# A change to a kernel

A Trainium2 kernel in raw Bass. Each change is traced through the code before it is run; then its result is given, and at the end why.

## The inputs

From the reference program:

~~~python
D_MODEL = 1024
BATCH = 1
SEQ = 256
DEPTH = 1
N_MIXERS = 2
RMS_EPS = 1e-6
GN_EPS = 1e-6
NEG_INF = -1e30
NSA_HEADS = 16
NSA_HEAD_DIM = 64
NSA_KV_GROUPS = 4
NSA_Q_PER_GROUP = NSA_HEADS // NSA_KV_GROUPS
NSA_WIDTH = NSA_HEADS * NSA_HEAD_DIM
NSA_KV_WIDTH = NSA_KV_GROUPS * NSA_HEAD_DIM
CMP_BLOCK = 32
CMP_STRIDE = 16
CMP_HIDDEN = 256
SLC_BLOCK = 64
SLC_TOPN = 16
SLC_Q_BLOCK = 32
WIN_SIZE = 512
WIN_Q_BLOCK = 128
FORCED_SCORE = 1e3
NSA_PROJ = NSA_WIDTH + 6 * NSA_KV_WIDTH + 3 * NSA_HEADS + 3 * NSA_WIDTH
REL_BUCKETS = 32
REL_MAX_DIST = 128
RET_HEADS = 4
RET_QK_DIM = 256
RET_V_DIM = 512
RET_QK_WIDTH = RET_HEADS * RET_QK_DIM
RET_WIDTH = RET_HEADS * RET_V_DIM
RET_CHUNK = 128
ROPE_BASE = 10000.0
RET_PROJ = 2 * RET_QK_WIDTH + 2 * RET_WIDTH
DEPTH_2 = 2
D_MIX = D_MODEL
SB_WIDTH = D_MIX // 2
CONV_WIDTH = D_MIX - SB_WIDTH
SB_HEAD_DIM = 64
SB_HEADS = SB_WIDTH // SB_HEAD_DIM
CONV_K = 3
Q_BLOCK = 128
D_FF = 7 * D_MODEL // 2
N_EXPERTS = 8
TOP_K = 2
def setup_inputs(seed=0):
    out = dict(first_inputs(seed))
    for name, value in second_inputs(seed + 1).items():
        if name != "x":
            out[name + "_2"] = value
    return out
def setup_inputs(seed=0):
    import zlib
    import numpy as np
    out = dict(_drawn_inputs(seed))
    spreads = {}
    factors = {'q_norm_g_2': 5.585,
     'k_norm_g_2': 4.736,
     'conv_b_2': 3.216,
     'attn_out_g_2': 2.892,
     'ple_norm_g_2': 81.075,
     'conv_out_g_2': 3.533,
     'ffn_norm_g_2': 4.069}
    for name, (base, spread) in spreads.items():
        noise = np.random.default_rng([zlib.crc32(name.encode()), seed]).standard_normal(out[name].shape)
        drawn = base * np.exp(spread * noise) if base else spread * noise
        out[name] = __import__('jax').numpy.asarray(drawn.astype(out[name].dtype))
    for name, factor in factors.items():
        out[name] = (out[name] * factor).astype(out[name].dtype)
    return out
~~~

## The kernel

This version passes the check below. Parts that the changes do not touch are left out, as marked.

~~~python
from contextlib import ExitStack
import numpy as np
import concourse.bass as bass
from concourse import mybir
F32 = mybir.dt.float32
F32R = mybir.dt.float32r
I32 = mybir.dt.int32
ALU = mybir.AluOpType
ACT = mybir.ActivationFunctionType
AX = mybir.AxisListType.X
P = 128
S = 256
NT = S // P
D = 1024
KD = D // P
NB = 512
KU = 4
# ... lines 18 to 28 left out
FF = 3584
NFB = FF // NB
NE = 8
EPS = 1e-6
RAW = 6
SPL = 3
AHEAD = SPL - 1
UNITS_ROUND = 2 * NFB * 2 + FF // (KU * P) * 2
BLOCKS_ROUND = 2 * NFB
def weight_units(w):
    def block(m, c0, n=NB, kt=KD):
        return [(m, k, min(KU, kt - k), c0, n) for k in range(0, kt, KU)]
# ... lines 41 to 64 left out
    before = nsa + mix(0) + ffn(w["d1"], w["d3"], w["d2"]) + ple(0) + mix(1)
    return before, ffn(w["m1"], w["m3"], w["m2"]), ple(1)
def first_unit_of():
    at, out = 0, {}
# ... lines 69 to 75 left out
def build(nc, t, out):
    U = first_unit_of()
# ... lines 78 to 87 left out
    for name, n, units in (("kv_c", 1, 2), ("q", 2, 2), ("kv_s", 1, 2), ("kv_w", 1, 2), ("gate", 1, 1),
                           ("cmp", 2, 2), ("z", 6, 2), ("nsa_out", 2, 2), ("in0", 6, 2), ("o0", 2, 2),
                           ("ffn0", BLOCKS_ROUND, 2), ("in1", 6, 2), ("o1", 2, 2), ("ffn1", BLOCKS_ROUND, 2)):
# ... lines 91 to 104 left out
    before, per_round, after = weight_units(weights)
    assert len(before) == U["ffn1"] and len(per_round) == UNITS_ROUND
    with ExitStack() as ctx:
        def sb(name, shape, dt=F32, scope=ctx):
            return scope.enter_context(nc.sbuf_tensor(name, shape, dt))
        raw = sb("raw", [P, RAW, KU * NB])
        whi = sb("whi", [P, SPL, KU * NB], F32R)
        wlo = sb("wlo", [P, SPL, KU * NB], F32R)
        h = sb("h", [P, NT, D])
        tok = sb("tok", [P, NT, D])
        xh = sb("xh", [P, KD, S], F32R)
        xl = sb("xl", [P, KD, S], F32R)
# ... lines 117 to 186 left out
        with ExitStack() as ff:
# ... lines 188 to 193 left out
            with ExitStack() as a:
# ... lines 195 to 198 left out
                xgh = sb("xgh", [P, KD, P], F32R, scope=a)
                xgl = sb("xgl", [P, KD, P], F32R, scope=a)
# ... lines 201 to 216 left out
        ps = ctx.enter_context(nc.psum_tensor("ps", [P, 8, NB], F32))
        bias_dram = nc.dram_tensor("bias_scratch", [NH, P, LREV], F32, kind="Internal").ap()
        per = {}
        def sem(name, each_round=0):
# ... lines 221 to 227 stand in the diff
        act_step, dve_step = sem("act_step"), sem("dve_step")
        pick_done = sem("pick_done", 1)
        pick_turned = sem("pick_turned", 1)
# ... lines 231 to 325 left out
        class Prog:
            def __init__(self):
                self.r, self.n, self.split, self.post = None, 0, 0, False
            def at(self, semaphore, n):
                k = per[semaphore.name]
# ... lines 331 to 345 stand in the diff
        ctx.enter_context(ld)
        block_ = ctx.enter_context(nc.Block())
        @block_.sync
        def _(sp):
            g = Prog()
            sp.dma_start(h[:], t["x"][0].rearrange("(t p) d -> p t d", p=P)).then_inc(x_loaded, 16)
            def load(u, unit, e=None):
# ... lines 353 to 359 stand in the diff
                    src = m[bass.ds(e, 1), k0 * P:(k0 + nk) * P, c0:c0 + n].rearrange("a (k p) n -> p (a k) n", p=P)
                sp.dma_start(raw[:, s, 0:nk * n].rearrange("p (k n) -> p k n", k=nk), src)\
                    .then_inc(unit_loaded[s], 16)
            for u, unit in enumerate(before):
                load(u, unit)
            with sp.Fori(0, NE) as r:
                g.r = r
                for j, unit in enumerate(per_round):
                    load(U["ffn1"] + j, unit, r)
            g.r = None
            sp.wait_ge(rounds_known, 1)
            rounds = sp.value_load(nround[0:1, 0:1], min_val=NE, max_val=2 * NE)
            with sp.If(rounds > NE):
                with sp.Fori(NE, 2 * NE) as r:
                    g.r = r
                    for j, unit in enumerate(per_round):
                        load(U["ffn1"] + j, unit, r - NE)
            g.r = rounds
            for j, unit in enumerate(after):
                load(U["ple1"] + j, unit)
            for j in range(2):
                sp.wait_ge(h_half, 3 + j)
                c = slice(j * NB, (j + 1) * NB)
                sp.dma_start(out[0][:, c].rearrange("(t p) d -> p t d", p=P), h[:, :, c])\
                    .then_inc(stored, 16)
            sp.wait_ge(stored, 32)
# ... lines 386 to 427 left out
        def _(act):
# ... lines 429 to 433 left out
            AC = nc.scalar.activation
            def split_to(u):
                while g.split <= u:
# ... lines 437 to 445 stand in the diff
                    ins = AC(tok[:, i, :], h[:, i, :], ACT.Square, accum_out=st[:, i:i + 1])
                step(ins)
                AC(st[:, 2:4], st[:, 0:2], ACT.Sqrt, scale=1.0 / D, bias=epst[:, 0:1])\
                    .then_inc(root_done, 1)
            def turned_high(k):
# ... lines 451 to 453 left out
                for j in range(KD):
                    ins = AC(xh[:, j, :], ps[:, 4 + j // 2, (j % 2) * S:(j % 2 + 1) * S], ACT.Copy,
                             scale=gains[:, k, j:j + 1])
                ins.then_inc(xh_done, 1)
            def both(b):
                return ps[:, pair(b):pair(b) + 2, :]
# ... lines 460 to 466 stand in the diff
            act.wait_ge(x_loaded, 16)
            act.wait_ge(eps_set, 1)
            norm(0)
            split_to(1)
# ... lines 471 to 477 stand in the diff
            ins.then_inc(banks_free[b % 2], 1)
            for i in range(2):
                split_to(U["q"] + 2 * i + 3)
                evac(B["q"] + i, tok[:, :, i * NB:(i + 1) * NB])
            act.wait_ge(windows_done, 1)
            AC(xwh[:], xw[:], ACT.Copy).then_inc(window_high, 1)
# ... lines 484 to 490 stand in the diff
                           ACT.Copy)
                AC(vs[:, i, :, :], ps[:, pair(b):pair(b) + 2, NG * DH:NB], ACT.Copy).then_inc(banks_free[b % 2], 1)
                if i == 0:
                    act.wait_ge(q_turned, 1)
                    AC(flat(qT[:]), flat(ps[:, 4:8, :]), ACT.Copy).then_inc(qT_done, 1)
            split_to(U["gate"] + 2)
            b = B["gate"]
            evac(b, gate[:], ps[:, pair(b):pair(b) + 2, 0:3 * NH], ACT.Sigmoid)
            act.wait_ge(k_turned, 1)
            AC(kT[:].rearrange("p a g n -> p (a g n)"), flat(ps[:, 4:8, :]), ACT.Copy).then_inc(kT_done, 1)
            for kv in range(2):
                split_to(U["cmp"] + 2 * kv + 3)
                b = B["cmp"] + kv
                evac(b, hc[:, kv, :], ps[0:NG * NC_, pair(b), 0:HC], ACT.Silu)
            act.wait_ge(cmp_logits, 1)
            AC(lc[:], lc[:], ACT.Exp, scale=SC).then_inc(cmp_exp, 1)
            def att(i):
# ... lines 508 to 510 left out
                nk = (T + 1) * P
                act.wait_ge(logits_done, i + 1)
                for r in range(RG):
                    ins = AC(sg[:, i % 2, r, 0:nk], sg[:, i % 2, r, 0:nk], ACT.Exp, scale=SC,
                             bias=ast_[:, i, 1, r:r + 1], accum_out=ast_[:, i, 2, r:r + 1])
                ins.then_inc(exp_done, 1)
            for kind, i in NSA_ORDER:
                if kind == "a":
                    att(i)
# ... lines 520 to 526 stand in the diff
                else:
                    split_to(U["z"] + i + AHEAD)
            act.wait_ge(y_turned, 1)
            AC(xh[:].rearrange("p k n -> p (k n)"), ps[:, 4:8, :].rearrange("p b n -> p (b n)"), ACT.Copy)\
# ... lines 531 to 536 left out
            for i in range(NT):
                ins = AC(ob[:, i, :], tok[:, i, :], ACT.Square, accum_out=st[:, 4 + i:5 + i])
            step(ins)
            AC(st[:, 6:8], st[:, 4:6], ACT.Sqrt, scale=1.0 / D, bias=epst[:, 0:1]).then_inc(post_root, 1)
            def ffn(nt, ub, bb, fb, high, first_extra=None, last_extra=None):
                def turn(f):
                    act.wait_ge(hidden_turned, g.at(hidden_turned, fb + f + 1))
                    src = ps[:, 4:6, :].rearrange("p t (k n) -> p k t n", k=KU) if nt == 2 else \
                        ps[:, 6 + f % 2, :].rearrange("p (k n) -> p k n", k=KU)
                    dst = high[:, f * KU:(f + 1) * KU, :]
                    if nt == 2:
                        dst = dst.rearrange("p k (t n) -> p k t n", t=NT)
                    AC(dst, src, ACT.Copy).then_inc(hidden_high, 1)
# ... lines 550 to 556 stand in the diff
                        turn(f - 1)
                    elif first_extra:
                        first_extra()
                    split_to(ub + 4 * f + 3 + AHEAD)
                if nt == 1:
# ... lines 562 to 566 left out
                split_to(ub + UNITS_ROUND - 1 + AHEAD)
            def mix(i):
# ... lines 569 to 571 left out
                for j in range(2):
# ... lines 573 to 575 left out
                    AC(qk_ss[:, j], qk_ss[:, j], ACT.Sqrt, scale=1.0 / DH, bias=epst[:, 0:1])\
# ... lines 577 to 583 left out
                for hb in range(2):
# ... lines 585 to 588 left out
                    step(AC(spa[:], ps[:, 4:8, 0:3 * P], ACT.Abs))
                    step(AC(spa[:], spa[:], ACT.Exp, scale=-1.0))
                    AC(spa[:], spa[:], ACT.Ln, bias=ones[:, 0:1]).then_inc(ln_done, 1)
# ... lines 592 to 594 left out
                    AC(wT[:], ps[:, 4:8, 0:3 * P], ACT.Exp).then_inc(stick_exp, 1)
                b = B[f"oT{i}"]
                act.wait_ge(pv_done, 2 * i + 2)
                AC(flat(mixT[:, 0:4, :]), flat(both(b)), ACT.Copy).then_inc(banks_free[b % 2], 1)
                act.wait_ge(banks_free[b % 2], g.freed(b))
                act.wait_ge(banks_free[(ib + 5) % 2], g.freed(ib + 5))
                AC(mixs[:], mixT[:], ACT.Square).then_inc(mix_squares, 1)
                act.wait_ge(mix_sums, i + 1)
                AC(rn[:], ps[:, 4:6, 0:S], ACT.Sqrt, scale=1.0 / NB, bias=epst[:, 0:1])\
                    .then_inc(mix_root, 1)
                act.wait_ge(mix_normed, i + 1)
                AC(xh[:], mixT[:], ACT.Copy).then_inc(mixh_done, 1)
# ... lines 607 to 610 left out
            def ple(i):
# ... lines 612 to 615 left out
                AC(flat(ptTh[:]), ps[:, 4, :], ACT.Copy).then_inc(ph_done, 1)
# ... lines 617 to 636 left out
            split_to(U["ffn1"] + 1)
            turned_high(5)
            act.wait_ge(router_loaded, 16)
            AC(rwh[:], rw[:], ACT.Copy).then_inc(router_high, 1)
            AC(xnh[:], tok[:], ACT.Copy).then_inc(xn_high, 1)
            act.wait_ge(logit_shift, 1)
            AC(gw[:], gw[:], ACT.Exp).then_inc(gate_exp, 1)
            def split_gathered(n):
                act.wait_ge(gathered, g.at(gathered, n + 1))
                for j in range(KD):
                    ins = AC(xgh[:, j, :], ps[:, 6 + j // 4, (j % 4) * P:(j % 4 + 1) * P], ACT.Copy,
# ... lines 648 to 652 left out
            with act.Fori(0, rounds) as r:
                g.r = r
                def copy_pick():
                    act.wait_ge(pick_turned, g.at(pick_turned, 1))
# ... lines 657 to 663 stand in the diff
            g.split = U["ffn1"] + 2
            g.post = True
            act.wait_ge(round_done, g.at(round_done, 1))
# ... lines 667 to 669 left out
        def _(dve):
# ... lines 671 to 674 left out
                dve.wait_ge(dve_step, g.n)
            V = nc.vector
            def split_to(u):
# ... lines 678 to 687 stand in the diff
                step(V.reciprocal(st[:, 8:10], st[:, 2:4]))
                for i in range(NT):
                    ins = V.tensor_scalar(tok[:, i, :], h[:, i, :], st[:, 8 + i:9 + i], None, ALU.mult)
                ins.then_inc(h_normed, 1)
            def turned_low(k):
                dve.wait_ge(xh_done, k + 1)
                for j in range(KD):
                    ins = V.scalar_tensor_tensor(out=xl[:, j, :], in0=ps[:, 4 + j // 2, (j % 2) * S:(j % 2 + 1) * S],
                                                 scalar=gains[:, k, j:j + 1], in1=xh[:, j, :].bitcast(F32),
                                                 op0=ALU.mult, op1=ALU.subtract)
# ... lines 698 to 711 left out
            for kv in range(2):
                for s in range(2):
                    q = slice(s * DH, (s + 1) * DH)
                    src = ps[q, 4 + 2 * kv:6 + 2 * kv, :].rearrange("p b n -> p (b n)")
                    src = src.rearrange("p (g c m s) -> p s m g c", g=NG, m=CS // 2, s=2)
                    for half in range(2):
                        ins = V.tensor_tensor(
                            xw[q, 0:XW].rearrange("p (v m g c) -> p v m g c", v=2, m=CB // 2, g=NG)[:, kv, 8 * half:8 * half + 8],
                            src[:, s, :, :, half:half + NC_],
                            pos2[q, kv, 8 * half:8 * half + 8].unsqueeze(2).unsqueeze(3)
# ... lines 722 to 724 left out
            V.tensor_tensor(xwl[:], xw[:], xwh[:].bitcast(F32), ALU.subtract).then_inc(window_low, 1)
# ... lines 726 to 730 left out
            for half in range(2):
                for j in range(2):
                    ins = V.tensor_copy(
                        hcR[:, half, j, :].rearrange("p (g r c) -> p g r c", g=2, r=RG),
                        hcT[:, 1, j, 2 * half * NC_:(2 * half + 2) * NC_].rearrange("p (g c) -> p g c", g=2)
# ... lines 736 to 739 left out
            for half in range(2):
                ins = V.tensor_tensor(
                    vcb[:, half], ps[0:8 * NC_, 6, half * DH:(half + 1) * DH].unsqueeze(1)
# ... lines 743 to 755 left out
            V.tensor_tensor(lcv, lcv, cst[:, 0, :].unsqueeze(2).broadcast_to([P, NT * NH, NC_]), ALU.subtract)\
# ... lines 757 to 777 left out
            def att(i):
                if i < 16:
                    T, half = (i // 2) % 2, (i // 4) % 2
                    grp = 2 * half + i % 2
                    nk = (T + 1) * P
# ... lines 783 to 785 left out
                    for r in range(RG):
                        hh = grp * RG + r
                        bank = 4 + 2 * (i % 2) + r % 2
# ... lines 789 to 803 left out
                if i >= 2 and (i - 2) % 2:
                    k = i - 2
                    T, half, br = (k // 2) % 2, (k // 4) % 2, k // 8
                    dve.wait_ge(pv_step, k + 1)
                    dve.wait_ge(exp_done, k + 1)
                    for s in (1, 0):
                        ins = V.reciprocal(grow[:, T, half * 8 + 4 * (1 - s):half * 8 + 4 * (1 - s) + 4],
                                           ast_[:, k - s, 2, :])
                    step(ins)
                    gs = grow[:, T, half * 8:half * 8 + 8]
                    step(V.tensor_tensor(gs, gs, gate[:, T, (br + 1) * NH + half * 8:(br + 1) * NH + half * 8 + 8],
                                           ALU.mult))
                    V.tensor_tensor(
                        ob[:, T, half * NB:(half + 1) * NB].rearrange("p (h d) -> p h d", d=DH),
                        ps[:, 2 + (k // 2) % 2, :].rearrange("p (h d) -> p h d", d=DH),
                        gs.unsqueeze(2).broadcast_to([P, 8, DH]), ALU.mult).then_inc(o_evac, 1)
            for kind, i in NSA_ORDER:
# ... lines 821 to 824 left out
                if i % 2:
                    n = i // 2
                    br, half = n // 2, n % 2
                    dve.wait_ge(z_done, n + 1)
                    dve.wait_ge(o_evac, max(1, 2 * (n - 1) + 1))
                    c = slice(half * NB, (half + 1) * NB)
# ... lines 831 to 837 left out
            V.tensor_tensor(xl[:].rearrange("p k n -> p (k n)"), ps[:, 4:8, :].rearrange("p b n -> p (b n)"),
                            xh[:].rearrange("p k n -> p (k n)").bitcast(F32), ALU.subtract)\
# ... lines 840 to 849 left out
            def ffn(nt, ub, bb, fb, high, low, extra=None, late=None):
                def turn(f):
                    dve.wait_ge(hidden_high, g.at(hidden_high, fb + f + 1))
                    src = ps[:, 4:6, :].rearrange("p t (k n) -> p k t n", k=KU) if nt == 2 else \
                        ps[:, 6 + f % 2, :].rearrange("p (k n) -> p k n", k=KU)
                    hi, lo = high[:, f * KU:(f + 1) * KU, :], low[:, f * KU:(f + 1) * KU, :]
                    if nt == 2:
                        for T in range(NT):
                            ins = V.tensor_tensor(lo[:, :, T * P:(T + 1) * P], src[:, :, T, :],
                                                  hi[:, :, T * P:(T + 1) * P].bitcast(F32), ALU.subtract)
                    else:
                        ins = V.tensor_tensor(lo, src, hi.bitcast(F32), ALU.subtract)
                    ins.then_inc(hidden_low, 1)
# ... lines 863 to 869 stand in the diff
                    V.tensor_tensor(ht[:, 0:nt, :], gt[:, 0:nt, :], ps[:, pair(b):pair(b) + nt, :], ALU.mult).then_inc(banks_free[b % 2], 1)
                    if f < NFB - 1:
                        split_to(ub + 4 * (f + 1) + 1 + AHEAD)
                        turn(f)
                if nt == 1:
# ... lines 875 to 879 left out
                split_to(ub + UNITS_ROUND - 1 + AHEAD)
                if late:
                    late()
            def mix(i):
# ... lines 884 to 904 left out
                V.tensor_scalar(qkT[:, 1].rearrange("p k n -> p (k n)"), ps[:, 6:8, :].rearrange("p b n -> p (b n)"),
                                qkg[:, i, 1:2], None, ALU.mult).then_inc(qkT_done, 1)
# ... lines 907 to 913 stand in the diff
                dve.wait_ge(banks_free[b % 2], g.freed(b))
                for j in range(4):
# ... lines 916 to 918 left out
                for k in (1, 2):
                    for j in range(4):
                        ins = V.scalar_tensor_tensor(out=cv[:, j, :], in0=cu[:, j, k:k + S],
                                                     scalar=convw[:, i, j, k:k + 1], in1=cv[:, j, :],
                                                     op0=ALU.mult, op1=ALU.add)
# ... lines 924 to 930 stand in the diff
                for hb in range(2):
                    n = 2 * i + hb
# ... lines 933 to 948 left out
                dve.wait_ge(mixh_done, i + 1)
                V.tensor_tensor(xl[:], mixT[:], xh[:].bitcast(F32), ALU.subtract).then_inc(mixl_done, 1)
# ... lines 951 to 957 stand in the diff
                ub, bb = U[f"ple{i}"], B[f"ple{i}"]
                split_to(ub + 1)
                turned_low(3 * i + 3)
                dve.wait_ge(ph_done, i + 1)
                V.tensor_tensor(ptTl[:].rearrange("p k n -> p (k n)"), ps[:, 4, :],
                                ptTh[:].rearrange("p k n -> p (k n)").bitcast(F32), ALU.subtract)\
# ... lines 964 to 968 left out
                else:
                    split_to(ub + 5)
# ... lines 971 to 977 stand in the diff
                    dve.wait_ge(banks_free[b % 2], g.freed(b))
                    c = slice(j * NB, (j + 1) * NB)
# ... lines 980 to 982 left out
            mix(0)
            norm(2)
# ... lines 985 to 991 stand in the diff
            norm(3)
            ple(0)
# ... lines 994 to 996 left out
            split_to(U["ffn1"] + 1)
            turned_low(5)
            dve.wait_ge(router_high, 1)
            V.tensor_tensor(rwl[:], rw[:], rwh[:].bitcast(F32), ALU.subtract).then_inc(router_low, 1)
            dve.wait_ge(xn_high, 1)
            V.tensor_tensor(xnl[:], tok[:], xnh[:].bitcast(F32), ALU.subtract).then_inc(xn_low, 1)
# ... lines 1003 to 1019 left out
            for T in range(NT):
                ins = V.tensor_scalar(gw[:, T], lg[:, T], st[:, 12 + T:13 + T], None, ALU.subtract)
# ... lines 1022 to 1034 left out
            step(V.tensor_scalar(slot[:, :, 0:NE], slot[:, :, 0:NE], 1.0, None, ALU.subtract))
            V.tensor_scalar(slot[:, :, NE:2 * NE], slot[:, :, 0:NE], float(P), None, ALU.subtract)
# ... lines 1037 to 1040 left out
            def make_pick(col, n):
                if n:
                    dve.wait_ge(pick_turned, g.at(pick_turned, n))
# ... lines 1044 to 1046 left out
            def split_gathered(n):
                dve.wait_ge(gather_high, g.at(gather_high, n + 1))
                for j in range(KD):
                    ins = V.scalar_tensor_tensor(
                        out=xgl[:, j, :], in0=ps[:, 6 + j // 4, (j % 4) * P:(j % 4 + 1) * P],
                        scalar=gains[:, 5, j:j + 1], in1=xgh[:, j, :].bitcast(F32), op0=ALU.mult,
                        op1=ALU.subtract)
                ins.then_inc(gather_low, 1)
            dve.wait_ge(rounds_known, 1)
            make_pick(slice(0, 1), 0)
# ... lines 1057 to 1059 left out
            with dve.Fori(0, rounds) as r:
# ... lines 1061 to 1065 left out
                ffn(1, U["ffn1"], B["ffn1"], NFB, mTh, mTl, extra=next_tokens)
                dve.wait_ge(y_high, g.at(y_high, 1))
                V.tensor_tensor(yl[:], ps[:, 4:6, :].rearrange("p b n -> p (b n)"), yh[:].bitcast(F32),
                                ALU.subtract).then_inc(y_low, 1)
                dve.wait_ge(scatter_done, g.at(scatter_done, 1))
# ... lines 1071 to 1076 left out
                dve.wait_ge(round_done, g.at(round_done, 2))
            g.r = rounds
            g.split = U["ffn1"] + 2
            g.post = True
# ... lines 1081 to 1083 left out
        def _(pe):
            g = Prog()
            mm = nc.tensor.matmul
            def turn(dst, src, idn=None):
                return nc.tensor.transpose(dst, src, ident if idn is None else idn)
            def split_view(u, nk, n):
# ... lines 1090 to 1111 stand in the diff
                for i in range(nu):
                    products(u + i, min(ku, kt - i * ku), n, hi, lo, i * ku, outs, i == 0, i == nu - 1)
            def start_block(b):
# ... lines 1115 to 1117 left out
            def turn_h(k, src=None):
                src = tok if src is None else src
                for j in range(KD):
# ... lines 1121 to 1130 left out
            mm(ps[0:NH, 0, 0:LREV], tabx[:], oh[:, 512:512 + LREV], start=True, stop=True)\
                .then_inc(tab_product, 1)
            for T in range(NT):
                for c in range(NC_):
                    i0 = 256 + P * T - CS * c - (CB - 1)
                    o = (T * NC_ + c) * NH
                    ins = mm(ps[:, 1, o:o + NH], oh[:, i0:i0 + P], tabx[:], start=True, stop=True)
# ... lines 1138 to 1142 left out
            X = (tile_of(xh), tile_of(xl))
            block(U["kv_c"], B["kv_c"], *X)
            block(U["q"], B["q"], *X)
# ... lines 1146 to 1151 left out
            block(U["q"] + 2, B["q"] + 1, *X)
            block(U["kv_s"], B["kv_s"], *X)
# ... lines 1154 to 1157 left out
            block(U["kv_w"], B["kv_w"], *X)
            block(U["gate"], B["gate"], *X, n=3 * NH, units=KD)
# ... lines 1160 to 1169 left out
            for kv in range(2):
                def window(x, kv=kv):
                    return lambda k, T: x[:, (kv * CB // 2 + k) * NG * NC_:(kv * CB // 2 + k) * NG * NC_ + P]
                block(U["cmp"] + 2 * kv, B["cmp"] + kv, window(xwh), window(xwl), kt=CB // 2, n=HC, nt=1, units=8)
# ... lines 1174 to 1212 left out
            def att(i):
                if i >= 2:
                    k = i - 2
                    T, half, br = (k // 2) % 2, (k // 4) % 2, k // 8
# ... lines 1217 to 1227 left out
                if i < 16:
                    T, half, br = (i // 2) % 2, (i // 4) % 2, i // 8
                    grp = 2 * half + i % 2
                    nk = (T + 1) * P
# ... lines 1232 to 1251 left out
            for kind, i in NSA_ORDER:
# ... lines 1253 to 1258 left out
                products(U["z"] + i, KU, NB, *X, (i % 2) * KU, zouts, i % 2 == 0, i % 2 == 1)
# ... lines 1260 to 1263 left out
            for i in range(2):
                b = B["nsa_out"] + i
                outs = [ps[:, pair(b) + T, :] for T in range(NT)]
                for k in range(2):
                    products(U["nsa_out"] + 2 * i + k, KU, NB, *X, k * KU, outs, k == 0, k == 1)
            def ffn(nt, ub, bb, fb, x, hx, acc, first_extra=None, extra=None):
                def turn_hidden(f):
                    pe.wait_ge(banks_free[(bb + 2 * f + 1) % 2], g.freed(bb + 2 * f + 1))
                    if nt == 2:
                        if f:
                            pe.wait_ge(hidden_low, g.at(hidden_low, f))
                        for T in range(NT):
                            for k in range(KU):
                                ins = turn(ps[:, 4 + T, k * P:(k + 1) * P], ht[:, T, k * P:(k + 1) * P])
                    else:
                        if f >= 2:
                            pe.wait_ge(hidden_low, g.at(hidden_low, fb + f - 1))
                        elif f == 0:
                            pe.wait_ge(pick_copied, g.at(pick_copied, 1))
                        for k in range(KU):
                            ins = turn(ps[:, 6 + f % 2, k * P:(k + 1) * P], ht[:, 0, k * P:(k + 1) * P])
                    ins.then_inc(hidden_turned, 1)
                for f in range(NFB):
                    block(ub + 4 * f, bb + 2 * f, *x, nt=nt)
# ... lines 1288 to 1291 left out
                    block(ub + 4 * f + 2, bb + 2 * f + 1, *x, nt=nt)
                u = ub + 4 * NFB
                nk = FF // P
                if nt == 2:
                    turn_hidden(NFB - 1)
                    pe.wait_ge(hidden_low, g.at(hidden_low, NFB))
                for k0 in range(0, nk, KU):
                    if nt == 1:
                        if k0 == 0:
                            pe.wait_ge(hidden_low, g.at(hidden_low, fb + NFB - 1))
                        if k0 == KU:
                            turn_hidden(NFB - 1)
                        if k0 == 3 * KU and extra:
                            extra()
                        if k0 == nk - KU:
                            pe.wait_ge(hidden_low, g.at(hidden_low, fb + NFB))
                    for half in range(2):
                        products(u, KU, NB, *hx, k0, [ps[:, acc(T, half), :] for T in range(nt)], k0 == 0,
                                 k0 == nk - KU)
                        u += 1
            def mix(i):
# ... lines 1313 to 1315 left out
                for j in range(3):
                    block(iu + 2 * j, ib + j, *X)
# ... lines 1318 to 1324 left out
                def block_T(j):
                    b = ib + j
                    start_block(b)
# ... lines 1328 to 1345 stand in the diff
                    for a in range(4):
                        hh = hb * 4 + a
                        q = slice((hh % 2) * DH, (hh % 2 + 1) * DH)
                        mm(ps[:, 4 + a, 0:S], qkT[q, 1, hh // 2, 0:P], qkT[q, 0, hh // 2, :], start=True,
                           stop=False, skip_group_check=True)
                        ins = mm(ps[:, 4 + a, S:S + P], qkT[q, 1, hh // 2, P:S], qkT[q, 0, hh // 2, P:S],
                                 start=False, stop=False, skip_group_check=True)
                    ins.then_inc(z_scores, 1)
                def stick(hb):
                    pe.wait_ge(sp_done, 2 * i + hb + 1)
                    for a in range(4):
                        for o, w_, x in (((0, S), ntri, (0, S)), ((S, S + P), ntri, (S, S + P)),
                                         ((P, S), nones, (S, S + P)), ):
                            mm(ps[:, 4 + a, o[0]:o[1]], w_, spb[:, a, x[0]:x[1]], start=False, stop=False,
                               skip_group_check=True)
                        for c in (0, S):
                            ins = mm(ps[:, 4 + a, c:c + P], ident, negm, start=False, stop=c == S,
                                     skip_group_check=True)
                    ins.then_inc(stick_done, 1)
                def pv(hb):
# ... lines 1366 to 1369 left out
                    for a in range(4):
                        hh = hb * 4 + a
                        q = slice((hh % 2) * DH, (hh % 2 + 1) * DH)
                        o = ps[q, pair(b) + hh // 4, ((hh // 2) % 2) * S:((hh // 2) % 2 + 1) * S]
                        mm(o, v2[:, 0, hh * DH:(hh + 1) * DH], wT[:, a, 0:S], start=True, stop=False,
                           skip_group_check=True)
                        ins = mm(o[:, P:S], v2[:, 1, hh * DH:(hh + 1) * DH], wT[:, a, S:S + P], start=False,
                                 stop=True, skip_group_check=True)
# ... lines 1378 to 1389 left out
                for half in range(2):
                    for j in range(4):
                        ins = mm(ps[:, 4 + half, 0:S], ones, mixs[:, half * 4 + j, :], start=j == 0, stop=j == 3)
                ins.then_inc(mix_sums, 1)
                pe.wait_ge(mixl_done, i + 1)
                for j in range(2):
                    block(U[f"o{i}"] + 2 * j, B[f"o{i}"] + j, *X)
            def ple(i):
# ... lines 1398 to 1406 left out
                for j in range(2):
                    block(ub + 2 * j, bb + j, *X)
                for j in range(2):
                    block(ub + 4 + j, bb + 2 + j, tile_of(ptTh), tile_of(ptTl), kt=2)
# ... lines 1411 to 1419 left out
            pe.wait_ge(banks_free[(B["o1"]) % 2], g.freed(B["o1"]))
            pe.wait_ge(banks_free[(B["o1"] + 1) % 2], g.freed(B["o1"] + 1))
# ... lines 1422 to 1434 left out
            mm(ps[:, 1, 2 * NE:3 * NE], ones, sel[:, 1, :], start=False, stop=True).then_inc(slots_counted, 1)
            def gather(n):
                pe.wait_ge(pick_done, g.at(pick_done, n + 1))
                if n:
                    pe.wait_ge(hidden_low, g.at(hidden_low, 2 * NFB))
# ... lines 1440 to 1453 left out
            with pe.Fori(0, rounds) as r:
                g.r = r
                pe.wait_ge(gather_low, g.at(gather_low, 1))
                def turn_pick():
                    pe.wait_ge(round_done, g.at(round_done, 1))
# ... lines 1459 to 1462 left out
                pe.wait_ge(y_low, g.at(y_low, 1))
                pe.wait_ge(gather_low, g.at(gather_low, 2))
# ... lines 1465 to 1517 left out
~~~

## The check

Each version is built for the chip and then run in the instruction-level simulator with its race detector on. The run must end, and the outputs must be finite and agree with the reference within bounds. A version can fail by a data race, a semaphore race, a deadlock, NaN or inf, wrong values, a read of memory that it has not written, or a refusal by the build. The simulator fills memory that was never written with NaN and refuses most reads of bytes that still belong to an earlier tile.

## Change 1, to the kernel above

~~~diff
--- before.py
+++ after.py
@@ -221,7 +221,7 @@
             per[name] = each_round
             return ctx.enter_context(nc.semaphore(name))
         unit_loaded = [sem(f"unit_loaded{s}", 16 * UNITS_ROUND // RAW) for s in range(RAW)]
-        high_done, low_done, unit_used = (sem(n, UNITS_ROUND) for n in ("high_done", "low_done", "unit_used"))
+        high_done, low_done, half_used = (sem(n, 2 * UNITS_ROUND) for n in ("high_done", "low_done", "half_used"))
         banks_free = [sem(f"banks_free{i}", BLOCKS_ROUND // 2) for i in range(2)]
         hidden_turned, hidden_high, hidden_low = (
             sem(n, NFB) for n in ("hidden_turned", "hidden_high", "hidden_low"))
@@ -331,15 +331,15 @@
                 return n if self.r is None or not k else self.r * k + n
             def through(self, b):
                 end = block_end[b] if not (self.post and b >= B["ple1"]) else U["ple1"] + ple_end[b - B["ple1"]]
-                return self.at(unit_used, end)
+                return self.at(half_used, 2 * end)
             def freed(self, b):
                 count = len([x for x in range(b % 2, b + 1, 2) if x not in z_blocks])
                 return self.at(banks_free[b % 2], count)
         def pair(b):
             return 2 * (b % 2)
         def unit_columns(v, post):
-            if v >= U["ffn1"] and not post:
-                return KU * NB
+            if (v >= U["ffn1"]) != post:
+                return KU * NB if v >= U["o1"] else before[v][2] * before[v][4]
             _, _, nk, _, n = after[v - U["ffn1"]] if post else before[v]
             return nk * n
         ld = nc.allow_non_contiguous_dma("small gains and constants")
@@ -353,7 +353,7 @@
                 m, k0, nk, c0, n = unit
                 s = u % RAW
                 if u >= RAW:
-                    sp.wait_ge(low_done, g.at(low_done, u - RAW + 1))
+                    sp.wait_ge(low_done, g.at(low_done, 2 * (u - RAW + 1)))
                 if e is None:
                     src = m[k0 * P:(k0 + nk) * P, c0:c0 + n].rearrange("(k p) n -> p k n", p=P)
                 else:
@@ -437,9 +437,12 @@
                     v = g.split
                     n = unit_columns(v, g.post)
                     act.wait_ge(unit_loaded[v % RAW], g.at(unit_loaded[v % RAW], 16 * (v // RAW + 1)))
-                    if v >= SPL:
-                        act.wait_ge(unit_used, g.at(unit_used, v - SPL + 1))
-                    AC(whi[:, v % SPL, 0:n], raw[:, v % RAW, 0:n], ACT.Copy).then_inc(high_done, 1)
+                    for half in range(2):
+                        if v >= SPL:
+                            last = half if unit_columns(v - SPL, g.post) == n else 1
+                            act.wait_ge(half_used, g.at(half_used, 2 * (v - SPL) + last + 1))
+                        c = slice(half * n // 2, (half + 1) * n // 2)
+                        AC(whi[:, v % SPL, c], raw[:, v % RAW, c], ACT.Copy).then_inc(high_done, 1)
                     g.split += 1
             def norm(k):
                 for i in range(NT):
@@ -460,7 +463,7 @@
             def flat(x):
                 return x.rearrange("p a n -> p (a n)")
             def evac(b, dst, src=None, func=ACT.Copy):
-                act.wait_ge(unit_used, g.through(b))
+                act.wait_ge(half_used, g.through(b))
                 AC(dst, both(b) if src is None else src, func).then_inc(banks_free[b % 2], 1)
             act.wait_ge(tab_product, 1)
             AC(revb[:], ps[0:NH, 0, 0:LREV], ACT.Copy).then_inc(rev_ready, 1)
@@ -471,7 +474,7 @@
             turned_high(0)
             split_to(U["q"] + 1)
             b = B["kv_c"]
-            act.wait_ge(unit_used, g.through(b))
+            act.wait_ge(half_used, g.through(b))
             for T in range(NT):
                 for s in range(2):
                     ins = AC(kc2[:, T, :, s, :], ps[:, pair(b) + T, :].rearrange("p (g d) -> p g d", d=DH), ACT.Copy)
@@ -484,7 +487,7 @@
             for i in range(2):
                 split_to(U["kv_s"] + 2 * i + 3)
                 b = B["kv_s"] + i
-                act.wait_ge(unit_used, g.through(b))
+                act.wait_ge(half_used, g.through(b))
                 for T in range(NT):
                     for s in range(2):
                         AC(kd[:, i, T, :, s, :], ps[:, pair(b) + T, 0:NG * DH].rearrange("p (g d) -> p g d", d=DH),
@@ -520,7 +523,7 @@
                 elif i % 2:
                     b = B["z"] + i // 2
                     split_to(U["z"] + i + AHEAD)
-                    act.wait_ge(unit_used, g.through(b))
+                    act.wait_ge(half_used, g.through(b))
                     if i // 2:
                         act.wait_ge(z_used, i // 2)
                     AC(zt[:], ps[:, 0:2, :], ACT.Silu).then_inc(z_done, 1)
@@ -550,7 +553,7 @@
                 for f in range(NFB):
                     b = bb + 2 * f
                     split_to(ub + 4 * f + 1 + AHEAD)
-                    act.wait_ge(unit_used, g.through(b))
+                    act.wait_ge(half_used, g.through(b))
                     act.wait_ge(banks_free[(b - 1) % 2], g.freed(b - 1))
                     AC(gt[:, 0:nt, :], ps[:, pair(b):pair(b) + nt, :], ACT.Silu).then_inc(banks_free[b % 2], 1)
                     if f:
@@ -657,7 +660,7 @@
                     AC(pickT[:], ps[:, 6, 0:2 * P].rearrange("p (t n) -> p t n", t=NT), ACT.Copy)\
                         .then_inc(pick_copied, 1)
                 ffn(1, U["ffn1"], B["ffn1"], NFB, mTh, copy_pick, lambda: split_gathered(1))
-                act.wait_ge(unit_used, g.at(unit_used, U["ffn1"] + UNITS_ROUND))
+                act.wait_ge(half_used, g.at(half_used, 2 * (U["ffn1"] + UNITS_ROUND)))
                 AC(yh[:], ps[:, 4:6, :].rearrange("p b n -> p (b n)"), ACT.Copy).then_inc(y_high, 1)
                 assert g.split == U["ffn1"] + UNITS_ROUND + 2
             g.r = rounds
@@ -678,10 +681,11 @@
                 while g.split <= u:
                     v = g.split
                     n = unit_columns(v, g.post)
-                    dve.wait_ge(high_done, g.at(high_done, v + 1))
-                    V.tensor_tensor(wlo[:, v % SPL, 0:n], raw[:, v % RAW, 0:n],
-                                    whi[:, v % SPL, 0:n].bitcast(F32), ALU.subtract)\
-                        .then_inc(low_done, 1)
+                    for half in range(2):
+                        dve.wait_ge(high_done, g.at(high_done, 2 * v + half + 1))
+                        c = slice(half * n // 2, (half + 1) * n // 2)
+                        V.tensor_tensor(wlo[:, v % SPL, c], raw[:, v % RAW, c], whi[:, v % SPL, c].bitcast(F32),
+                                        ALU.subtract).then_inc(low_done, 1)
                     g.split += 1
             def norm(k):
                 dve.wait_ge(root_done, k + 1)
@@ -863,7 +867,7 @@
                 for f in range(NFB):
                     b = bb + 2 * f + 1
                     split_to(ub + 4 * f + 3 + AHEAD)
-                    dve.wait_ge(unit_used, g.through(b))
+                    dve.wait_ge(half_used, g.through(b))
                     dve.wait_ge(banks_free[(b - 1) % 2], g.freed(b - 1))
                     if fb + f:
                         dve.wait_ge(hidden_turned, g.at(hidden_turned, fb + f))
@@ -907,7 +911,7 @@
                 split_to(iu + 9 + AHEAD)
                 b = ib + 4
                 dve.wait_ge(banks_free[(ib + 3) % 2], g.freed(ib + 3))
-                dve.wait_ge(unit_used, g.through(b))
+                dve.wait_ge(half_used, g.through(b))
                 V.tensor_tensor(cu[:, :, 2:S + 2],
                                 ps[:, pair(b):pair(b) + 2, :].rearrange("p b (k n) -> p (b k) n", n=S),
                                 uT[:], ALU.mult).then_inc(banks_free[b % 2], 1)
@@ -924,7 +928,7 @@
                     step(ins)
                 split_to(iu + 11 + AHEAD)
                 b = ib + 5
-                dve.wait_ge(unit_used, g.through(b))
+                dve.wait_ge(half_used, g.through(b))
                 V.tensor_tensor(mixT[:, 4:8, :],
                                 ps[:, pair(b):pair(b) + 2, :].rearrange("p b (k n) -> p (b k) n", n=S),
                                 cv[:], ALU.mult).then_inc(banks_free[b % 2], 1)
@@ -951,7 +955,7 @@
                 for j in range(2):
                     split_to(U[f"o{i}"] + 2 * j + 1 + AHEAD)
                     b = B[f"o{i}"] + j
-                    dve.wait_ge(unit_used, g.through(b))
+                    dve.wait_ge(half_used, g.through(b))
                     c = slice(j * NB, (j + 1) * NB)
                     V.tensor_tensor(h[:, :, c], h[:, :, c], ps[:, pair(b):pair(b) + 2, :], ALU.add).then_inc(banks_free[b % 2], 1)
             def ple(i):
@@ -971,7 +975,7 @@
                 for j in range(2):
                     b = bb + 2 + j
                     dve.wait_ge(banks_free[(b - 2) % 2], g.freed(b - 2))
-                    dve.wait_ge(unit_used, g.through(b))
+                    dve.wait_ge(half_used, g.through(b))
                     if i or j:
                         dve.wait_ge(h_half, 2 * i + j)
                     V.tensor_tensor(pm[:], ps[:, pair(b):pair(b) + 2, :], pg[:, j], ALU.mult).then_inc(banks_free[b % 2], 1)
@@ -985,7 +989,7 @@
             split_to(U["ffn0"] + 1)
             turned_low(2)
             def add_dense():
-                dve.wait_ge(unit_used, g.at(unit_used, U["ple0"]))
+                dve.wait_ge(half_used, g.at(half_used, 2 * U["ple0"]))
                 V.tensor_tensor(h[:], h[:], ps[:, 4:8, :].rearrange("p (t b) n -> p t (b n)", t=NT), ALU.add)\
                     .then_inc(dense_added, 1)
             ffn(2, U["ffn0"], B["ffn0"], 0, hTh, hTl, late=add_dense)
@@ -1090,22 +1094,25 @@
                 s = u % SPL
                 return (whi[:, s, 0:nk * n].rearrange("p (k n) -> p k n", k=nk),
                         wlo[:, s, 0:nk * n].rearrange("p (k n) -> p k n", k=nk))
-            def products(u, nk, n, hi, lo, k0, outs, first, last, only=True, final=True):
+            def products(u, nk, n, hi, lo, k0, outs, first, last):
                 wh, wl = split_view(u, nk, n)
-                pe.wait_ge(low_done, g.at(low_done, u + 1))
-                for k in range(nk):
-                    for T, o in enumerate(outs):
-                        a, b = hi(k0 + k, T), lo(k0 + k, T)
-                        mm(o, a, wh[:, k, :], start=first and k == 0, stop=False)
-                        mm(o, a, wl[:, k, :], start=False, stop=False)
-                        ins = mm(o, b, wh[:, k, :], start=False, stop=last and k == nk - 1)
-                ins.then_inc(unit_used, 1)
-                return ins
+                for half in range(2):
+                    ks = range(half * nk // 2, (half + 1) * nk // 2)
+                    pe.wait_ge(high_done, g.at(high_done, 2 * u + half + 1))
+                    for k in ks:
+                        for T, o in enumerate(outs):
+                            mm(o, hi(k0 + k, T), wh[:, k, :], start=first and k == 0, stop=False)
+                            mm(o, lo(k0 + k, T), wh[:, k, :], start=False, stop=False)
+                    pe.wait_ge(low_done, g.at(low_done, 2 * u + half + 1))
+                    for k in ks:
+                        for T, o in enumerate(outs):
+                            ins = mm(o, hi(k0 + k, T), wl[:, k, :], start=False, stop=last and k == nk - 1)
+                    ins.then_inc(half_used, 1)
             def tile_of(x):
                 return lambda k, T: x[:, k, T * P:(T + 1) * P]
-            def block(u, b, hi, lo, kt=KD, n=NB, m=P, nt=NT, fixed=None, units=None):
-                bank = pair(b) if fixed is None else fixed
-                outs = [ps[0:m, bank + T, 0:n] for T in range(nt)]
+            def block(u, b, hi, lo, kt=KD, n=NB, nt=NT, units=None):
+                bank = pair(b)
+                outs = [ps[:, bank + T, 0:n] for T in range(nt)]
                 start_block(b)
                 ku = units or KU
                 nu = -(-kt // ku)
@@ -1328,18 +1335,25 @@
                     for v in range(2):
                         u = iu + 2 * j + v
                         wh, wl = split_view(u, KU, NB)
-                        pe.wait_ge(low_done, g.at(low_done, u + 1))
-                        for k in range(KU):
-                            kk = v * KU + k
-                            for c in range(4):
-                                o = ps[:, pair(b) + c // 2, (c % 2) * S:(c % 2 + 1) * S]
-                                w_ = slice(c * P, (c + 1) * P)
-                                f = kk == 0 and c % 2 == 0
-                                mm(o, wh[:, k, w_], xh[:, kk, :], start=f, stop=False, skip_group_check=True)
-                                mm(o, wh[:, k, w_], xl[:, kk, :], start=False, stop=False, skip_group_check=True)
-                                ins = mm(o, wl[:, k, w_], xh[:, kk, :], start=False, stop=kk == KD - 1,
-                                         skip_group_check=True)
-                        ins.then_inc(unit_used, 1)
+                        for half in range(2):
+                            ks = range(half * KU // 2, (half + 1) * KU // 2)
+                            pe.wait_ge(high_done, g.at(high_done, 2 * u + half + 1))
+                            for k in ks:
+                                kk = v * KU + k
+                                for c in range(4):
+                                    o = ps[:, pair(b) + c // 2, (c % 2) * S:(c % 2 + 1) * S]
+                                    w_ = wh[:, k, c * P:(c + 1) * P]
+                                    mm(o, w_, xh[:, kk, :], start=kk == 0 and c % 2 == 0, stop=False,
+                                       skip_group_check=True)
+                                    mm(o, w_, xl[:, kk, :], start=False, stop=False, skip_group_check=True)
+                            pe.wait_ge(low_done, g.at(low_done, 2 * u + half + 1))
+                            for k in ks:
+                                kk = v * KU + k
+                                for c in range(4):
+                                    o = ps[:, pair(b) + c // 2, (c % 2) * S:(c % 2 + 1) * S]
+                                    ins = mm(o, wl[:, k, c * P:(c + 1) * P], xh[:, kk, :], start=False,
+                                             stop=kk == KD - 1, skip_group_check=True)
+                            ins.then_inc(half_used, 1)
                 def scores(hb):
                     if hb:
                         pe.wait_ge(stick_exp, 2 * i + hb)
~~~

### Trace

1. Hunks in order.
- Semaphores: `high_done`, `low_done` and `half_used` (was `unit_used`), per-round count now `2 * UNITS_ROUND`.
- `through`: waits `half_used` at `2 * end`.
- `unit_columns`: sizes also for a unit below `ffn1` after the rounds.
- SP `load`: `low_done` at `2 * (u - RAW + 1)`, guarding `raw`.
- ACT `split_to`: two half copies `raw` to `whi`, each with its own `half_used` wait.
- ACT `evac`, kv_c, kv_s, z, ffn and end-of-round waits: renamed, the last doubled.
- DVE `split_to`: two half subtractions into `wlo`.
- DVE ffn, mix, o, ple waits: renamed; `add_dense` doubled.
- PE `products`: two halves, high products after `high_done`, the `wl` products after `low_done`; two parameters and a return value go.
- PE `block`: `m`, `fixed` go.
- PE `block_T`: the same split, with weights stationary.

2. Do the column halves match the k halves? Columns run over `half * n // 2` with n = nk * cols; PE takes `range(half * nk // 2, ...)`. For nk = 4, cols = 512, columns 0:1024 hold k = 0, 1, and 1024:2048 hold k = 2, 3. The gate uses `units=KD`, nk = 8, cols 48, n = 384: columns 0:192 are k = 0..3. cmp has nk = 8 over a `kt` of 16; with HC = 256, n = 2048 and half 0 is k = 0..3. ple's `kt=2` gives nk = 2: half 0 is k = 0, columns 0:512. FF // P = 28 is a multiple of 4. Every nk seen is even, so no k straddles a half and neither range is empty; `ins` is always bound.

3. Semaphore counts, first trips. Unit 0: ACT increments `high_done` to 1 and 2; DVE waits 2*0+0+1 = 1, then 2, and raises `low_done` to 1 and 2. PE waits the same two values and raises `half_used` to 1 and 2. SP at u = 6 waits `low_done` at 2*(6-6+1) = 2, so both halves of raw slot 0 have been read by DVE, and by ACT before it through `high_done`. ACT at v = 3, half 0 waits `half_used` at 2*0+0+1 = 1; half 1 waits 2.

4. Can whi be overwritten while read? The half-0 columns of unit v-3 are read by DVE (ended before its `low_done` increment, which PE awaits) and by PE. `ins.then_inc(half_used, 1)` hangs on the last low matmul of that half; the Trainium skill's TensorE page says matmuls start and complete in program order, so the earlier high reads are done as well. Equal n means equal byte halves, even for nk = 8 by 256 against nk = 4 by 512. `wlo` follows: DVE writes its half only after `high_done`, which comes after that same `half_used` wait.

5. What if the sizes differ? Around the gate, n = 384 follows a 2048 unit in a slot: `last` becomes 1 in both halves, so the wait is for both halves of the earlier unit. Going back to 2048, the gate unit's full use is awaited, and the still older 2048 unit was used earlier on the same PE queue. The region is clear.

6. Rounds. UNITS_ROUND = 2*7*2 + 7*2 = 42, a multiple of 3 and of 6, so slots recur. On entry `g.split` is ffn1+2. Its v-3 = ffn1-1; `unit_columns(ffn1-1, False)` takes `before[v]`, an o1 unit of 2048, equal to n, and the wait is r*84 + 2*(ffn1-1) + half + 1. In round 0 this is o1's last unit; in round 1 it is 84 further, the last unit of round 0. A middle unit ffn1+20 waits on ffn1+17 in the same round. The last splits are ffn1+42 and +43, two ahead, which are the next round's first two; `assert g.split == U["ffn1"] + UNITS_ROUND + 2` still holds.

7. After the rounds. `g.post` is set and `g.split = U["ffn1"] + 2`. For v = ffn1+2, v-3 = ffn1-1 would index `after[-1]` under the old function. The new test is `(False) != True`, and as ffn1-1 is at least U["o1"], 2048 comes back: truly the size of the last expert unit. Index 4, a `kt=2` unit, has n = 1024; v-3 is index 1 with 2048, so `last` is 1. The waits use rounds*84 plus the base, which matches what PE has counted.

8. The counts in `through`: `self.at(half_used, 2 * end)` equals all halves of `end` units. `add_dense` waits 2*U["ple0"], the old unit count doubled. The end of round waits 2*(ffn1+42) plus r*84. Each semaphore has one incrementing engine: ACT, DVE, PE respectively. No wait can be met by a foreign increment on the printed lines.

9. PSUM accumulation in `products`. For unit 0, half 0, k = 0, each T begins with `start=True` on its own bank; the later products carry start False. The final write in each bank is the `wl` product with k = nk-1 in half 1, carrying stop. Is a start issued again later? `first and k == 0` is true only in half 0 of the first unit. Each bank therefore sees one start.

10. `block_T`: bank holds c = 0 in columns 0:256 and c = 1 in 256:512. At kk = 0, c = 0 starts and clears the bank's bits; c = 1 then finds them clear and overwrites, as the PSUM page of the Trainium skill describes. `xl` and low products come later and add. kk goes 0, 1, then 2, 3, then v = 1 gives 4..7; stop falls on the low products at kk = 7. The operands are the same float32r tiles, 128 stationary columns and 256 moving.

11. PE now begins before `low_done`. Does anything lean on the old wait to order DVE data? Within the weights only `wh` is read then, covered by `high_done`. The activations: the o blocks follow `pe.wait_ge(mixl_done, i + 1)`; expert blocks follow `gather_low`; the down products have `hidden_low` at k0 == 0 and k0 == nk - KU for one tile, and NFB for two. Bank reuse goes through `start_block` for the units that `block` and `block_T` take, and through `y_low` for the scatter into banks 4 and 5. For the first X, cmp and ple the waits on the low operands lie in left-out lines, so they cannot be checked. The old `low_done` was run two units ahead and would seldom have covered those operands.

12. Deadlock? PE's new early waits are on values ACT raises before DVE could raise the old one; ACT's half-0 wait asks less than before, half 1 asks the same. Each whole-unit threshold is the old event. For the three semaphores all engines still visit units in the same order, and the `AHEAD` splits are unmoved. No new edge closes a cycle.

13. Build details. The printed calls to `block` use only `kt`, `n`, `nt`, `units`, and none uses the return of `products`. With m = 128 dropped, the output slice is all 128 partitions, as the default gave. Left-out lines might still name `unit_used`, but no printed one does. DVE's second input and ACT's slices keep dtype and partition start; element offsets such as 192 are aligned.

14. Weighing. No fault follows from printed lines. The riskiest new access is ACT's half-0 write of `whi` while PE may still work on half 1 of the older unit; `last = half if unit_columns(v - SPL, g.post) == n else 1` closes it, helped by the `o1` case after the rounds. Rounding order changes only slightly. Forecast: the version passes.

Verdict before the run: it passes the check (chance of passing: 90 in 100).

### Result

The version passed the check.

## Why change 1 passed

A near version failed with a data race:

~~~text
RaceCondition: Single-core race (core 0)
WRITE(whi) without proper synchronization with prior op READ(whi) which is PE instruction #3031, but this WRITE is only synchronized with PE instructions through #3027.
Prior Instruction I-7668 :  PE Matmult out=[dt.float32@ps_set+1536:[[4096, 128], [1, 512]]] in=[dt.float32r@whi_set+512:[[6144, 128], [1, 512]], dt.float32r@ptTl_set+384:[[512, 128], [1, 128]]] start_tensor_calc=False stop_tensor_calc=False tile_size=(128, 128) tile_position=(0, 0) 
[cut]
~~~

From that version to this one:

~~~diff
--- before.py
+++ after.py
@@ -339,6 +339,6 @@
             return 2 * (b % 2)
         def unit_columns(v, post):
-            if v >= U["ffn1"] and not post:
-                return KU * NB
+            if (v >= U["ffn1"]) != post:
+                return KU * NB if v >= U["o1"] else before[v][2] * before[v][4]
             _, _, nk, _, n = after[v - U["ffn1"]] if post else before[v]
             return nk * n
@@ -440,5 +440,6 @@
                     for half in range(2):
                         if v >= SPL:
-                            act.wait_ge(half_used, g.at(half_used, 2 * (v - SPL) + half + 1))
+                            last = half if unit_columns(v - SPL, g.post) == n else 1
+                            act.wait_ge(half_used, g.at(half_used, 2 * (v - SPL) + last + 1))
                         c = slice(half * n // 2, (half + 1) * n // 2)
                         AC(whi[:, v % SPL, c], raw[:, v % RAW, c], ACT.Copy).then_inc(high_done, 1)
~~~

The place most likely to break is a `whi` slot that passes from a short unit to a long one. `block(ub + 4 + j, bb + 2 + j, tile_of(ptTh), tile_of(ptTl), kt=2)` gives units of 2 * 512 = 1024 columns, so PE's half 1 reads 512:1024. A following 2048-column unit writes 0:1024 in its half 0.

The near version waited `2 * (v - SPL) + half + 1`, which for half 0 covers only the short unit's first half. Its message shows this: `whi_set+512` is slot 0, k = 1; `ptTl_set+384` is k = 1, T = 1; and `ps_set+1536` is bank 3. A half holds six matmuls, four with `wh` and two with `wl`. If #3027 ends half 0, #3031 is the fourth of half 1, `mm(o, lo(k0 + k, T), wh[:, k, :]`. The message does not name the writer; likely it is ACT's half-0 copy of a 2048-column unit after ple0.

Here `last = half if unit_columns(v - SPL, g.post) == n else 1` sees 1024 against 2048 and waits for both halves. The changed `unit_columns` gives the old unit's true size across the end of the rounds too. The deciding rule, from code and message: a write must await every reader of the columns it covers.

On a chip. No chip run of this version is shown, and a pass in the simulator leaves that open.

The trace in hindsight. The forecast was right. Step 5 decides it: unequal sizes set `last` to 1. It worked the gate's 384 columns; the same line closes ple0's 1024-to-2048 change, which the trace never ran and where the near version likely raced. Step 7 took only the opposite change, 2048 to 1024.

Step 12 is false in "ACT's half-0 wait asks less than before": with unequal sizes `last` is 1, so half 0 waits for 2 * (v - SPL) + 2, the whole unit, as the old wait did. The deadlock argument survives.

Step 11 left the first X, cmp and ple operands open on left-out lines, and "would seldom have covered those operands" is a guess; the pass settles these in the simulator. Step 13's doubt about a leftover `unit_used` is settled by the build.

To carry over. When a whole-buffer wait is split into half waits and the slot holds units of different sizes, check which columns each new half covers against the old unit's halves, especially where a short unit is followed by a longer one and where the size lookup crosses a loop's end.
